# A change to a kernel

A Trainium2 kernel in Tile. Each change is traced through the code before it is run; then its result is given, and at the end why.

## The inputs

From the reference program:

~~~python
D_MODEL = 1024
BATCH = 1
SEQ = 512
DEPTH = 2
CHUNK = 128
N_MIXERS = 2
N_SGU_LAYERS = (DEPTH + 1) // 2
N_RET_LAYERS = DEPTH // 2
EPS = 1e-6
SGU_WIDTH = D_MODEL
SGU_GROUPS = 8
SGU_GROUP_DIM = SGU_WIDTH // SGU_GROUPS
RET_HEADS = 4
RET_QK_DIM = D_MODEL // RET_HEADS
RET_V_DIM = 2 * D_MODEL // RET_HEADS
RET_QK_WIDTH = RET_HEADS * RET_QK_DIM
RET_V_WIDTH = RET_HEADS * RET_V_DIM
RET_IN_WIDTH = 2 * RET_QK_WIDTH + 2 * RET_V_WIDTH
ROPE_BASE = 10000.0
FFN_HIDDEN = -(-8 * D_MODEL // (3 * 256)) * 256
kernel_name = "hybrid_sgu_retention_trunk"
_drawn_inputs = setup_inputs
def setup_inputs(seed: int = 0) -> dict:
    key = jax.random.key(seed)
    ks = jax.random.split(key, 16)
    f32 = jnp.float32
    def nrm(k, shape, scale):
        return jax.random.normal(k, shape, f32) * scale
    na, nb = N_SGU_LAYERS, N_RET_LAYERS
    x = jax.random.normal(ks[0], (BATCH, SEQ, D_MODEL), f32)
    positions = jnp.broadcast_to(jnp.arange(SEQ, dtype=jnp.int32), (BATCH, SEQ))
    return {
        "x": x,
        "positions": positions,
        "mix_norm_g": 1.0 + nrm(ks[1], (DEPTH, D_MODEL), 0.02),
        "ffn_norm_g": 1.0 + nrm(ks[2], (DEPTH, D_MODEL), 0.02),
        "final_norm_g": 1.0 + nrm(ks[3], (D_MODEL,), 0.02),
        "sgu_w_in": nrm(ks[4], (na, D_MODEL, 2 * SGU_WIDTH), D_MODEL ** -0.5),
        "sgu_w_s": nrm(ks[5], (na, SGU_GROUPS, CHUNK, CHUNK), CHUNK ** -0.5),
        "sgu_b_s": 1.0 + nrm(ks[6], (na, SGU_GROUPS, CHUNK), 0.02),
        "sgu_ln_g": 1.0 + nrm(ks[7], (na, SGU_WIDTH), 0.02),
        "sgu_ln_b": nrm(ks[8], (na, SGU_WIDTH), 0.02),
        "sgu_w_out": nrm(ks[9], (na, SGU_WIDTH, D_MODEL), SGU_WIDTH ** -0.5),
        "ret_w_in": nrm(ks[10], (nb, D_MODEL, RET_IN_WIDTH), D_MODEL ** -0.5),
        "ret_gn_g": 1.0 + nrm(ks[11], (nb, RET_V_WIDTH), 0.02),
        "ret_w_out": nrm(ks[12], (nb, RET_V_WIDTH, D_MODEL), RET_V_WIDTH ** -0.5),
        "ffn_w_gu": nrm(ks[13], (DEPTH, D_MODEL, 2 * FFN_HIDDEN), D_MODEL ** -0.5),
        "ffn_w_down": nrm(ks[14], (DEPTH, FFN_HIDDEN, D_MODEL), FFN_HIDDEN ** -0.5),
    }
def setup_inputs(seed=0):
    import zlib
    import numpy as np
    out = dict(_drawn_inputs(seed))
    spreads = {}
    factors = {'ffn_norm_g': 2.939,
     'final_norm_g': 3.003,
     'sgu_b_s': 3.881,
     'sgu_ln_g': 5.808,
     'sgu_ln_b': 6.458,
     'ret_gn_g': 7.015}
    for name, (base, spread) in spreads.items():
        noise = np.random.default_rng([zlib.crc32(name.encode()), seed]).standard_normal(out[name].shape)
        drawn = base * np.exp(spread * noise) if base else spread * noise
        out[name] = __import__('jax').numpy.asarray(drawn.astype(out[name].dtype))
    for name, factor in factors.items():
        out[name] = (out[name] * factor).astype(out[name].dtype)
    return out
~~~

## The kernel

This version passes the check below.

~~~python
from contextlib import ExitStack
import concourse.bass as bass
import concourse.tile as tile
from concourse import mybir
from concourse.masks import make_identity
from concourse._compat import with_exitstack
F32 = mybir.dt.float32
F32R = mybir.dt.float32r
I32 = mybir.dt.int32
AF = mybir.ActivationFunctionType
ALU = mybir.AluOpType
PSUM = bass.MemoryType.PSUM
P = 128
T = 512
D = 1024
NC = T // P
KD = D // P
FF = 2816
KF = FF // P
HEADS = 4
GROUPS = 8
WAKE = 5
PREP = 3
FETCH = 6
N_GEN = 22
N_RAW = 6
N_TMP = 5
EPS = 1e-6
INV2PI = 0.15915494309189535
TWOPI = 6.283185307179586
def inv2pi_parts():
    parts, rest, bit = [], INV2PI_EXACT, 14
    for _ in range(5):
        whole = rest >> (EXACT_BITS - bit)
        parts.append(float(whole) * 2.0 ** -bit)
        rest -= whole << (EXACT_BITS - bit)
        bit += 12
    return parts
EXACT_BITS = 96
INV2PI_EXACT = 0x28BE60DB9391054A7F09D5F4
class Job:
    def __init__(self, fetch=None, prep=None, run=None):
        self.fetch, self.prep, self.run = fetch, prep, run
def pipeline(jobs):
    n = len(jobs)
    weighted = [i for i, j in enumerate(jobs) if j.prep is not None]
    f = p = 0
    done = 0
    for i, job in enumerate(jobs):
        while f < len(weighted) and f < done + FETCH:
            jobs[weighted[f]].fetch()
            f += 1
        while p < len(weighted) and p < done + PREP:
            jobs[weighted[p]].prep()
            p += 1
        if job.prep is not None:
            done += 1
        job.run()
@with_exitstack
def trunk(ctx, tc, x, positions, mix_g, ffn_g, fin_g, sgu_w_in, sgu_w_s, sgu_b_s, sgu_ln_g, sgu_ln_b,
          sgu_w_out, ret_w_in, ret_gn_g, ret_w_out, ffn_w_gu, ffn_w_down, invf, decay, out):
    nc = tc.nc
    const = ctx.enter_context(tc.tile_pool(name="const", bufs=1))
    xpool = ctx.enter_context(tc.tile_pool(name="xpool", bufs=1))
    gen = ctx.enter_context(tc.tile_pool(name="gen", bufs=N_GEN))
    raws = ctx.enter_context(tc.tile_pool(name="raws", bufs=N_RAW))
    tmp = ctx.enter_context(tc.tile_pool(name="tmp", bufs=N_TMP))
    small = ctx.enter_context(tc.tile_pool(name="small", bufs=2))
    psp = ctx.enter_context(tc.tile_pool(name="psp", bufs=4, space=PSUM))
    W2 = 2 * T
    H = T // 2
    def G(name, dtype=F32, shape=(P, 2, T)):
        return gen.tile(list(shape), dtype, tag="g", name=name)
    def RAW(name, dtype=F32, shape=(P, 4, T)):
        return raws.tile(list(shape), dtype, tag="r", name=name)
    def TMP(name):
        return tmp.tile([P, T], F32, tag="t", name=name)
    def PS(name, shape=(P, 2, T)):
        return psp.tile(list(shape), F32, tag="ps", name=name)
    def f32(t):
        return t.bitcast(F32)
    jobs = []
    def captured(*fns):
        n = len(jobs)
        for fn in fns:
            fn()
        new = jobs[n:]
        del jobs[n:]
        units = []
        for j in new:
            if j.prep is not None or not units:
                units.append([j])
            else:
                units[-1].append(j)
        return units
    def merged(a, b):
        i = j = 0
        while i < len(a) or j < len(b):
            if j == len(b) or (i < len(a) and i * len(b) <= j * len(a)):
                jobs.extend(a[i])
                i += 1
            else:
                jobs.extend(b[j])
                j += 1
    def then(fn):
        jobs.append(Job(run=fn))
    late = []
    def late_one():
        if late:
            late.pop(0)()
    ident = const.tile([P, P], F32, name="ident")
    make_identity(nc, ident)
    ones = const.tile([P, P], F32, name="ones")
    nc.gpsimd.memset(ones, 1.0)
    onesr = const.tile([P, P], F32R, name="onesr")
    nc.vector.tensor_copy(onesr, ones)
    nc.scalar.activation(const.tile([P, 1], F32, name="first"), ones[:, 0:1], AF.Gelu_apprx_tanh)
    wake = PS("wake")
    for _ in range(WAKE):
        nc.tensor.matmul(wake[:, 0, 0:P], ones, ones, start=True, stop=True)
    rows_in = {}
    def load_rows(queue, name, *srcs):
        n = sum(w.shape[0] * w.shape[1] for w in srcs) // P
        rows_in[name] = const.tile([n, P], F32, name=f"{name}_rows")
        r = 0
        for w in srcs:
            k = w.shape[0] * w.shape[1] // P
            queue.dma_start(rows_in[name][r:r + k], w.rearrange("l (m p) -> (l m) p", p=P))
            r += k
    def rows_to_cols(name):
        n = rows_in[name].shape[0]
        ps = PS(f"{name}_ps")
        nc.tensor.transpose(ps[:, 0, 0:n], rows_in[name], ident[0:n, 0:n])
        cols = const.tile([P, n], F32, name=f"{name}_cols")
        nc.vector.tensor_copy(cols, ps[:, 0, 0:n])
        return lambda m: cols[:, m:m + 1]
    def fetch_tile(name, w, k0, nk, slices):
        wr = G(f"wr_{name}")
        c = 0
        for c0, n in slices:
            src = w[k0 * P:(k0 + nk) * P, c0:c0 + n].rearrange("(a p) n -> p a n", p=P)
            nc.sync.dma_start(wr[:, 0:nk, c:c + n], src)
            c += n
        return wr
    def split(src, name, nk=2, cols=None):
        wh, wl = G(f"wh_{name}", F32R), G(f"wl_{name}", F32R)
        h, l, s = wh[:, 0:nk, :], wl[:, 0:nk, :], src[:, 0:nk, :]
        if cols is None:
            nc.scalar.activation(h, s, AF.Copy)
            nc.vector.tensor_tensor(l, s, f32(h), ALU.subtract)
        else:
            for a in range(nk):
                nc.scalar.activation(h[:, a, :], s[:, a, :], AF.Copy, scale=cols[a])
                nc.vector.scalar_tensor_tensor(l[:, a, :], s[:, a, :], cols[a], f32(h[:, a, :]), ALU.mult, ALU.subtract)
        return wh, wl
    class Weights:
        def __init__(self, name, w, k0, slices, col_of=None):
            self.name, self.w, self.k0, self.slices = name, w, k0, slices
            self.cols = None if col_of is None else [col_of(k0 + a) for a in range(2)]
        def fetch(self):
            self.raw = fetch_tile(self.name, self.w, self.k0, 2, self.slices)
        def prep(self):
            self.h, self.l = split(self.raw, self.name, 2, self.cols)
    def three(o, ah, al, bh, bl, start, stop):
        nc.tensor.matmul(o, ah, bh, start=start, stop=False, skip_group_check=True)
        nc.tensor.matmul(o, ah, bl, start=False, stop=False, skip_group_check=True)
        nc.tensor.matmul(o, al, bh, start=False, stop=stop, skip_group_check=True)
    XH = xpool.tile([P, KD, T], F32R, name="XH")
    XL = xpool.tile([P, KD, T], F32R, name="XL")
    X = xpool.tile([P, NC, D], F32, name="X")
    def project_t(name, w, slices, evac, col_of=None, halves=False, mid=None):
        ws = [Weights(f"{name}_{kp}", w, 2 * kp, slices, col_of) for kp in range(KD // 2)]
        ps = []
        def run(kp, t0, t1):
            if not ps:
                ps.extend(PS(f"ps_{name}_{i}") for i in range(2))
            for m in range(4):
                o = ps[m // 2][:, m % 2, t0:t1]
                for a in range(2):
                    k = 2 * kp + a
                    sl = slice(m * P, (m + 1) * P)
                    first = k == 0 and (t1 == T)
                    three(o, ws[kp].h[:, a, sl], ws[kp].l[:, a, sl], XH[:, k, t0:t1], XL[:, k, t0:t1],
                          first, k == KD - 1)
        for kp in range(KD // 2):
            if halves:
                jobs.append(Job(ws[kp].fetch, ws[kp].prep, lambda kp=kp: run(kp, H, T)))
                if kp in (0, 2):
                    then(late_one)
            else:
                jobs.append(Job(ws[kp].fetch, ws[kp].prep, lambda kp=kp: run(kp, 0, T)))
            if mid and kp in mid:
                then(mid[kp])
        if halves:
            for kp in range(KD // 2):
                then(lambda kp=kp: run(kp, 0, H))
                if mid and ("h", kp) in mid:
                    then(mid["h", kp])
        then(lambda: evac(ps))
    def project_n(name, w, slices, evac, col_of=None):
        ws = [Weights(f"{name}_{kp}", w, 2 * kp, slices, col_of) for kp in range(KD // 2)]
        ps = []
        def run(kp):
            if not ps:
                ps.extend(PS(f"ps_{name}_{i}") for i in range(2))
            for c in range(NC):
                natural_step(ps[c // 2][:, c % 2, :], c, kp, (ws[kp].h, ws[kp].l))
        for kp in range(KD // 2):
            jobs.append(Job(ws[kp].fetch, ws[kp].prep, lambda kp=kp: run(kp)))
        then(lambda: evac(ps))
    def natural_step(o, c, kp, w):
        wh, wl = w
        for a in range(2):
            k = 2 * kp + a
            sl = slice(c * P, (c + 1) * P)
            three(o, XH[:, k, sl], XL[:, k, sl], wh[:, a, :], wl[:, a, :], k == 0, k == KD - 1)
    PRODUCTS = ("P1", "P7", "P6", "Q4", "P5", "P2", "P3")
    def seven(name, w, r0, np_, c1, c2, A, evac, mid=None):
        steps = [(s, min(2, np_ - s)) for s in range(0, np_, 2)]
        raw = {}
        parts = {}
        acc = {}
        def load(key, i, j, s, nk):
            raw[key, s] = fetch_tile(f"{name}_{key}_{s}", w, r0 + i * np_ + s, nk, ((c1, T) if j == 0 else (c2, T),))
        def fetch(p, s, nk):
            if p == "P1":
                load("b11", 0, 0, s, nk)
            elif p == "P7":
                load("b12", 0, 1, s, nk)
                load("t", 1, 1, s, nk)
            elif p == "Q4":
                load("b21", 1, 0, s, nk)
            elif p == "P2":
                load("b21", 1, 0, s, nk)
            elif p == "P3":
                load("b22", 1, 1, s, nk)
        def add(dst, other, s, nk):
            d, o = raw[dst, s][:, 0:nk, :], raw[other, s][:, 0:nk, :]
            nc.vector.tensor_tensor(d, d, o, ALU.add)
        def prep(p, s, nk):
            use = {"P1": "b11", "P7": "t", "P6": "t", "Q4": "t", "P5": "b12", "P2": "b21", "P3": "b22"}[p]
            extra = {"P7": "b12", "P6": "b11", "Q4": "b21", "P5": "b11"}.get(p)
            if extra:
                add(use, extra, s, nk)
            parts[p, s] = split(raw[use, s], f"{name}_{p}_{s}", nk)
        chain = {"P1": "X", "P7": "Y", "P6": "X", "Q4": "Y", "P5": "X", "P2": "Z", "P3": "X"}
        opens = ("P1", "P7", "P2")
        closes = ("Q4", "P2", "P3")
        def matmuls(p, s, nk, c):
            o = acc[chain[p]]
            ah, al = A(p)
            wh, wl = parts[p, s]
            cs = slice(c * P, (c + 1) * P)
            for a in range(nk):
                k = s + a
                three(o[:, c, :], ah[:, k, cs], al[:, k, cs], wh[:, a, :], wl[:, a, :],
                      p in opens and k == 0, p in closes and k == np_ - 1)
        def run(p, s, nk):
            if p in opens and s == 0:
                acc[chain[p]] = PS(f"{chain[p]}_{name}")
            last = p == PRODUCTS[-1]
            if s == 0:
                i = PRODUCTS.index(p)
                for q in PRODUCTS[i:i + 3]:
                    A(q)
            if not last:
                for c in range(2):
                    matmuls(p, s, nk, c)
            elif s + nk == np_:
                for c in range(2):
                    for s_, nk_ in steps:
                        matmuls(p, s_, nk_, c)
                    if c == 0:
                        late_one()
                        late_one()
                    evac(p, acc, c)
                return
            if s + nk == np_:
                evac(p, acc, None)
                if mid and p in mid:
                    mid[p]()
        for p in PRODUCTS:
            for s, nk in steps:
                jobs.append(Job(lambda p=p, s=s, nk=nk: fetch(p, s, nk),
                                lambda p=p, s=s, nk=nk: prep(p, s, nk),
                                lambda p=p, s=s, nk=nk: run(p, s, nk)))
    def combos(name, raw, np_):
        made = {}
        sums = {}
        def quarter(i, j):
            return raw[j][:, 0:np_, i * H:(i + 1) * H]
        def new(n, dtype=F32):
            return G(f"{name}_{n}", dtype, (P, 4, H))[:, 0:np_, :]
        def summed(n, a, b, op, dst=None):
            sums[n] = new(n) if dst is None else sums[dst]
            nc.vector.tensor_tensor(sums[n], a, b, op)
        def A(p):
            if p in made:
                return made[p]
            sign = 1.0
            if p == "P1":
                src = quarter(0, 0)
            elif p == "P7":
                summed("S3", quarter(0, 0), quarter(1, 0), ALU.subtract)
                src = sums["S3"]
            elif p == "P6":
                summed("S1", quarter(1, 0), quarter(1, 1), ALU.subtract)
                summed("S2", sums["S1"], quarter(0, 0), ALU.subtract)
                src = sums["S2"]
            elif p == "Q4":
                src = quarter(1, 1)
            elif p == "P5":
                src, sign = sums["S1"], -1.0
            elif p == "P2":
                src = quarter(0, 1)
            else:
                summed("S4", sums["S2"], quarter(0, 1), ALU.add, "S2")
                src, sign = sums["S4"], -1.0
            h, l = new(f"{p}h", F32R), new(f"{p}l", F32R)
            if sign == 1.0:
                nc.scalar.activation(h, src, AF.Copy)
                nc.vector.tensor_tensor(l, src, f32(h), ALU.subtract)
            else:
                nc.scalar.activation(h, src, AF.Copy, scale=sign)
                nc.vector.scalar_tensor_tensor(l, src, sign, f32(h), ALU.mult, ALU.subtract)
            made[p] = (h, l)
            return made[p]
        return A
    def into_x(p, acc, c):
        def plus(i, j, ps, op):
            q = X[:, 2 * i:2 * i + 2, j * T:(j + 1) * T]
            nc.vector.tensor_tensor(q, q, ps, op)
        if p == "P1":
            plus(0, 0, acc["X"], ALU.add)
        elif p == "P7":
            plus(1, 1, acc["Y"], ALU.subtract)
        elif p == "P6":
            plus(1, 0, acc["X"], ALU.add)
        elif p == "Q4":
            plus(1, 0, acc["Y"], ALU.add)
        elif p == "P5":
            plus(1, 1, acc["X"], ALU.subtract)
        elif p == "P2":
            plus(0, 0, acc["Z"], ALU.add)
        elif c == 1:
            plus(0, 1, acc["X"], ALU.subtract)
    def last_rows(name, w, k0, raws, ready):
        where = [(r, a) for r, (get, n) in enumerate(raws) for a in range(n)]
        kt = len(where)
        hl = {}
        ps = {}
        def left(r):
            if r not in hl:
                get, n = raws[r]
                h, l = RAW(f"{name}_h{r}", F32R), RAW(f"{name}_l{r}", F32R)
                for a in range(0, n, 2):
                    v = slice(a, min(a + 2, n))
                    nc.scalar.activation(h[:, v, :], get()[:, v, :], AF.Copy)
                    nc.vector.tensor_tensor(l[:, v, :], get()[:, v, :], f32(h[:, v, :]), ALU.subtract)
                hl[r] = h, l
            return hl[r]
        ws = {(kp, j): Weights(f"{name}_{kp}_{j}", w, k0 + 2 * kp, ((j * T, T),), None)
              for kp in range(kt // 2) for j in range(2)}
        def step(kp, j, c):
            if c not in ps:
                ps[c] = PS(f"ps_{name}_{c}")
            for a in range(2):
                k = 2 * kp + a
                r, i = where[k]
                h, l = left(r)
                cs = slice(c * P, (c + 1) * P)
                wt = ws[kp, j]
                three(ps[c][:, j, :], h[:, i, cs], l[:, i, cs], wt.h[:, a, :], wt.l[:, a, :], k == 0, k == kt - 1)
        n_all = kt // 2 - 2
        for kp in range(n_all):
            for j in range(2):
                t = ws[kp, j]
                jobs.append(Job(t.fetch, t.prep, lambda kp=kp, j=j: [step(kp, j, c) for c in (3, 2, 1, 0)]))
        norm = chunk_norm(name, ready)
        def chunk(c, kps, js):
            for j in js:
                for kp in kps:
                    step(kp, j, c)
        ends = list(range(n_all, kt // 2))
        for j in range(2):
            for kp in ends:
                t = ws[kp, j]
                jobs.append(Job(t.fetch, t.prep, lambda kp=kp, j=j: step(kp, j, 3)))
        then(lambda: norm(3, ps[3]))
        for c in (2, 1, 0):
            then(lambda c=c: chunk(c, ends, (0,)))
            if c < 2:
                then(late_one)
            then(lambda c=c: chunk(c, ends, (1,)))
            then(lambda c=c: norm(c, ps[c]))
        return left
    def rsqrt_cols(src, n, scale, name):
        a = small.tile([P, n], F32, tag="ra", name=f"ra_{name}")
        nc.vector.tensor_scalar(a, src, scale, EPS, ALU.mult, ALU.add)
        return rsqrt_of(a, n, name)
    def rsqrt_of(a, n, name):
        i = small.tile([P, n], I32, tag="ri", name=f"ri_{name}")
        nc.vector.tensor_scalar(i, a.bitcast(I32), 1, None, ALU.logical_shift_right)
        y = small.tile([P, n], F32, tag="ry", name=f"ry_{name}", bufs=4)
        nc.vector.tensor_scalar(y.bitcast(I32), i, -1.0, float(0x5F3759DF), ALU.mult, ALU.add)
        for s in range(3):
            t = small.tile([P, n], F32, tag="rt", name=f"rt_{name}_{s}")
            nc.vector.tensor_tensor(t, y, y, ALU.mult)
            u = small.tile([P, n], F32, tag="ru", name=f"ru_{name}_{s}")
            nc.vector.scalar_tensor_tensor(u, t, -0.5, a, ALU.mult, ALU.mult)
            z = small.tile([P, n], F32, tag="ry", name=f"ry_{name}_{s}", bufs=4)
            nc.vector.scalar_tensor_tensor(z, u, 1.5, y, ALU.add, ALU.mult)
            y = z
        return y
    def rows_of(cols, dst, name):
        ch = small.tile([P, NC], F32R, tag="ch", name=f"ch_{name}")
        nc.vector.tensor_copy(ch, cols)
        cl = small.tile([P, NC], F32R, tag="cl", name=f"cl_{name}")
        nc.vector.tensor_tensor(cl, cols, f32(ch), ALU.subtract)
        ps = PS(f"rp_{name}")
        for i, part in enumerate((ch, cl)):
            dg = tmp.tile([P, NC, P], F32R, tag="t", name=f"dg{i}_{name}")
            nc.vector.tensor_tensor(
                dg, ident[:, None, :].to_broadcast([P, NC, P]), f32(part)[:, :, None].to_broadcast([P, NC, P]), ALU.mult)
            nc.tensor.matmul(ps[:, 0, :], onesr, dg.rearrange("p c t -> p (c t)"), start=(i == 0), stop=(i == 1))
        nc.vector.tensor_copy(dst, ps[:, 0, :])
    def gain_tile(name, g):
        t = G(name, F32, (P, D))
        nc.sync.dma_start(t, g.to_broadcast([P, D]))
        return t
    def chunk_norm(name, ready):
        ss = small.tile([P, NC], F32, tag="ss", name=f"ss_{name}")
        def norm(c, ps):
            xc = X[:, c, :]
            nc.vector.tensor_tensor(xc, xc, ps.rearrange("p j n -> p (j n)"), ALU.add)
            sq = G(f"sq_{name}_{c}", F32, (P, D))
            nc.scalar.activation(sq, xc, AF.Square, accum_out=ss[:, c:c + 1])
            ready(c, norm_factor(ss[:, c:c + 1], f"{name}_{c}"))
        return norm
    def norm_factor(ss, name):
        a, root, r, u, t, z = (small.tile([P, 1], F32, tag=f"nf{i}", name=f"nf{i}_{name}") for i in range(6))
        nc.vector.tensor_scalar(a, ss, 1.0 / D, EPS, ALU.mult, ALU.add)
        nc.scalar.activation(root, a, AF.Sqrt)
        nc.vector.reciprocal(r, root)
        nc.vector.scalar_tensor_tensor(u, r, -0.5, a, ALU.mult, ALU.mult)
        nc.vector.tensor_tensor(t, u, r, ALU.mult)
        nc.vector.scalar_tensor_tensor(z, t, 1.5, r, ALU.add, ALU.mult)
        return z
    def turn(c, src, name):
        ps = PS(f"xT_{name}_{c}", (P, KD, P))
        for k in range(KD):
            nc.tensor.transpose(ps[:, k, :], src[:, k * P:(k + 1) * P], ident)
        cs = slice(c * P, (c + 1) * P)
        nc.scalar.activation(XH[:, :, cs], ps, AF.Copy)
        nc.vector.tensor_tensor(XL[:, :, cs], ps, f32(XH[:, :, cs]), ALU.subtract)
        return ps
    def normed(name, g, more=None):
        gt = []
        def ready(c, r):
            if not gt:
                gt.append(gain_tile(f"g_{name}", g))
            xs = G(f"xs_{name}_{c}", F32, (P, D))
            nc.vector.scalar_tensor_tensor(xs, X[:, c, :], r, gt[0], ALU.mult, ALU.mult)
            def turn_late():
                ps = turn(c, xs, name)
                if more is not None:
                    more(c, ps)
            late.append(turn_late)
        return ready
    ss2 = small.tile([P, NC], F32, tag="ss2", name="ss2", bufs=1)
    w_in = sgu_w_in[0]
    def load_x(c):
        for j in range(2):
            nc.sync.dma_start(X[:, c, j * T:(j + 1) * T], x[c * P:(c + 1) * P, j * T:(j + 1) * T])
    def square_in(c):
        sq = G(f"xq{c}", F32, (P, D))
        if c == 0:
            nc.vector.scalar_tensor_tensor(sq, X[:, c, :], 1.0, X[:, c, :], ALU.mult, ALU.mult, accum_out=ss2[:, c:c + 1])
        else:
            nc.scalar.activation(sq, X[:, c, :], AF.Square, accum_out=ss2[:, c:c + 1])
    load_rows(nc.gpsimd, "mix0", mix_g[0:1])
    load_x(0)
    v0w = [None] * NC
    wr = G("wr_v0_0")
    for a in range(2):
        nc.sync.dma_start(wr[:, a, :], w_in[a * P:(a + 1) * P, D:D + T])
    mix0_col = rows_to_cols("mix0")
    turn(0, X[:, 0, :], "in")
    vps = [PS(f"ps_v0_{i}") for i in range(2)]
    for i in range(NC):
        if i > 0:
            wr = fetch_tile(f"v0_{i}", w_in, 2 * i, 2, ((D, T),))
        if i + 1 < NC:
            load_x(i + 1)
        v0w[i] = split(wr, f"v0_{i}", 2, [mix0_col(2 * i + a) for a in range(2)])
        for c in range(i):
            natural_step(vps[c // 2][:, c % 2, :], c, i, v0w[i])
        for kp in range(i + 1):
            natural_step(vps[i // 2][:, i % 2, :], i, kp, v0w[kp])
        square_in(i)
        if i + 1 < NC:
            turn(i + 1, X[:, i + 1, :], "in")
    rc = rsqrt_cols(ss2, NC, 1.0 / D, "n0")
    v = [[None, None] for _ in range(2)]
    st = [small.tile([P, 2, nc.vector.BN_STATS_DIM], F32, tag=f"bn{c}", name=f"bn{c}", bufs=1) for c in range(NC)]
    def activate_v(j, ps):
        for i in range(2):
            v[i][j] = G(f"v{i}_{j}")
            for a in range(2):
                c = 2 * i + a
                nc.scalar.activation(v[i][j][:, a, :], ps[i][:, a, :], AF.Gelu_apprx_tanh, scale=rc[:, c:c + 1])
                nc.vector.bn_stats(st[c][:, j, :], v[i][j][:, a, :])
    activate_v(0, vps)
    load_rows(nc.gpsimd, "gains", ret_gn_g, sgu_ln_g, sgu_ln_b)
    gain_col = rows_to_cols("gains")
    def gn_col(m):
        return gain_col(m)
    def lng_col(g):
        return gain_col(16 + g)
    def lnb_col(g):
        return gain_col(24 + g)
    wst = G("wst", F32, (P, GROUPS, P))
    add_b = G("add_b", F32, (P, GROUPS, P))
    wsn = G("wsn", F32, (P, GROUPS, P))
    nc.sync.dma_start(wsn, sgu_w_s[0].rearrange("g t s -> t g s"))
    nc.sync.dma_start(add_b, sgu_b_s.to_broadcast([1, GROUPS, P]).rearrange("l g t -> l (g t)").to_broadcast([P, GROUPS * P]).rearrange("p (g t) -> p g t", t=P)
                      if False else sgu_b_s.rearrange("l g t -> l (g t)").to_broadcast([P, GROUPS * P]))
    R = G("R0")[:, 0, :]
    def prepare_mix():
        ps = PS("wsT", (P, GROUPS, P))
        for g in range(GROUPS):
            nc.tensor.transpose(ps[:, g, :], wsn[:, g, :], ident)
        nc.vector.tensor_copy(wst, ps)
        nc.gpsimd.affine_select(
            out=wst, in_=wst, compare_op=ALU.is_ge, fill=0.0, base=0,
            pattern=[[0, GROUPS], [1, P]], channel_multiplier=-1)
    def prepare_bias():
        ps = PS("rowsum", (P, GROUPS, P))
        for j in range(2):
            nc.tensor.matmul(ps[:, 4 * j:4 * j + 4, :], ones, wst[:, 4 * j:4 * j + 4, :], start=True, stop=True)
        for g in range(GROUPS):
            nc.vector.scalar_tensor_tensor(add_b[:, g, :], ps[:, g, :], lnb_col(g), add_b[:, g, :], ALU.mult, ALU.add)
    def normalize_v():
        mv = small.tile([P, NC, 2], F32, tag="mv", name="mv", bufs=1)
        for c in range(NC):
            nc.vector.bn_aggr(mv[:, c, :], st[c].rearrange("p j s -> p (j s)"))
        rs = rsqrt_cols(mv[:, :, 1], NC, 1.0, "ln")
        for j in range(2):
            for c in range(NC):
                vc = v[c // 2][j][:, c % 2, :]
                nc.vector.tensor_scalar(vc, vc, mv[:, c, 0:1], rs[:, c:c + 1], ALU.subtract, ALU.mult)
    def after_v1(ps):
        rows_of(rc, R, "n0")
        activate_v(1, ps)
        normalize_v()
        prepare_mix()
    project_n("v1", w_in, ((D + T, T),), after_v1, mix0_col)
    mx = [None] * KD
    yraw = [None, None]
    def gate_u(j, ps):
        yraw[j] = RAW(f"y{j}")
        for i in range(4):
            g = 4 * j + i
            t = TMP(f"ur{g}")
            nc.vector.tensor_tensor(t, ps[i // 2][:, i % 2, :], R, ALU.mult)
            u = TMP(f"u{g}")
            nc.scalar.activation(u, t, AF.Gelu_apprx_tanh)
            nc.vector.tensor_tensor(yraw[j][:, i, :], u, mx[g // 2][:, g % 2, :], ALU.mult)
    def mix(j):
        for i in range(4):
            g = 4 * j + i
            if i % 2 == 0:
                ps = PS(f"mix{g}")
                mx[g // 2] = G(f"mx{g}")
            for c in range(NC):
                nc.tensor.matmul(ps[:, i % 2, c * P:(c + 1) * P], v[c // 2][j][:, c % 2, i * P:(i + 1) * P], wst[:, g, :],
                                 start=True, stop=True)
            nc.vector.scalar_tensor_tensor(
                mx[g // 2][:, g % 2, :].rearrange("p (c t) -> p c t", t=P), ps[:, i % 2, :].rearrange("p (c t) -> p c t", t=P),
                lng_col(g), add_b[:, None, g, :].to_broadcast([P, NC, P]), ALU.mult, ALU.add)
    def after_u0(ps):
        prepare_bias()
        mix(0)
        gate_u(0, ps)
    def after_u1(ps):
        mix(1)
        gate_u(1, ps)
    project_t("u0", w_in, ((0, T),), after_u0, mix0_col)
    project_t("u1", w_in, ((T, T),), after_u1, mix0_col)
    last_rows("so", sgu_w_out[0], 0, [(lambda j=j: yraw[j], 4) for j in range(2)], normed("f0", ffn_g[0:1]))
    cos_t = [None]
    sin_t = [None]
    CS = const.tile([P, 2, T], F32, name="CS")
    def rotary_tables():
        pos = tmp.tile([P, T], I32, tag="t", name="pos")
        nc.sync.dma_start(pos, positions.to_broadcast([P, T]))
        inv = const.tile([P, 1], F32, name="inv")
        nc.sync.dma_start(inv, invf)
        posf = TMP("posf")
        nc.vector.tensor_copy(posf, pos)
        ang = TMP("ang")
        nc.vector.tensor_scalar(ang, posf, inv, None, ALU.mult)
        ahl = G("ahl")
        ah, al = ahl[:, 0, :], ahl[:, 1, :]
        nc.vector.tensor_copy(ah.bitcast(F32R), ang)
        nc.vector.tensor_tensor(al, ang, ah, ALU.subtract)
        yield
        parts = inv2pi_parts()
        n_terms = [0]
        def frac(t, o):
            n_terms[0] += 1
            n = tmp.tile([P, T], I32, tag="t", name=f"turn{n_terms[0]}")
            nc.vector.tensor_copy(n, t)
            nc.vector.tensor_tensor(o, t, n, ALU.subtract)
            return o
        def times(t, part, plus=None):
            n_terms[0] += 1
            o = TMP(f"turns{n_terms[0]}")
            if plus is None:
                nc.vector.tensor_scalar(o, t, part, None, ALU.mult)
            else:
                nc.vector.scalar_tensor_tensor(o, t, part, plus, ALU.mult, ALU.add)
            return o
        low = times(ah, parts[4])
        low = times(al, parts[3], low)
        low = times(ah, parts[3], low)
        total = G("turns")[:, 0, :]
        nc.vector.scalar_tensor_tensor(total, al, parts[2], low, ALU.mult, ALU.add)
        yield
        for t, part in ((ah, parts[2]), (al, parts[1]), (ah, parts[1]), (al, parts[0]), (ah, parts[0])):
            f = times(t, part)
            f = frac(f, TMP(f"frac{n_terms[0]}"))
            s = TMP(f"sum{n_terms[0]}")
            nc.vector.tensor_tensor(s, total, f, ALU.add)
            frac(s, total)
            yield
        quarter = TMP("quarter")
        nc.vector.tensor_scalar(quarter, total, 0.25, None, ALU.add)
        quarter = frac(quarter, TMP("quarter_turns"))
        nc.scalar.activation(CS[:, 1, :], total, AF.Sin, scale=TWOPI)
        nc.scalar.activation(CS[:, 0, :], quarter, AF.Sin, scale=TWOPI)
    def feed_forward(l, ready, extra=None):
        w = ffn_w_gu[l]
        hraw = [[None, None] for _ in range(3)]
        def where(k):
            seg = min(k // 8, 2)
            return seg, (k - 8 * seg) // 4, k % 4
        def group(j):
            def evac(ps):
                if extra is not None:
                    extra(j)
                sl = G(f"silu{l}_{j}")
                nc.scalar.activation(sl, ps[0], AF.Silu)
                seg, half, pos = where(2 * j)
                if pos == 0:
                    hraw[seg][half] = RAW(f"h{l}_{seg}_{half}")
                nc.vector.tensor_tensor(hraw[seg][half][:, pos:pos + 2, :], sl, ps[1], ALU.mult)
            project_t(f"gu{l}_{j}", w, ((j * 2 * P, 2 * P), (FF + j * 2 * P, 2 * P)), evac, halves=(j == 0))
        def down(i):
            seven(f"dn{l}_{i}", ffn_w_down[l], 8 * i, 4, 0, T, A[i], into_x)
        A = [combos(f"h{l}_{i}", hraw[i], 4) for i in range(2)]
        for j in range(4):
            group(j)
        for i, js in ((0, range(4, 8)), (1, range(8, 11))):
            then(lambda i=i: A[i]("P1"))
            merged(captured(*(lambda j=j: group(j) for j in js)), captured(lambda: down(i)))
        last_rows(f"dn{l}_2", ffn_w_down[l], 16, [(lambda: hraw[2][0], 4), (lambda: hraw[2][1], 2)], ready)
    rsum = {}
    SH = {}
    XR = [None, None]
    def retention_in(c, ps):
        if XR[0] is None:
            for j in range(2):
                XR[j] = RAW(f"xr{j}")
        cs = slice(c * P, (c + 1) * P)
        for j in range(2):
            nc.scalar.activation(XR[j][:, :, cs], ps[:, 4 * j:4 * j + 4, :], AF.Copy)
    rotary = rotary_tables()
    feed_forward(0, normed("r", mix_g[1:2], retention_in), lambda j: next(rotary, None))
    def xA():
        made = {}
        def q(T_, i, j):
            return T_[:, 4 * j:4 * j + 4, i * H:(i + 1) * H]
        def qr(i, j):
            return XR[j][:, :, i * H:(i + 1) * H]
        def pair(n, src, sign):
            hl = RAW(f"x{n}", F32R, (P, 2, 4, H))
            h, l = hl[:, 0], hl[:, 1]
            nc.scalar.activation(h, src, AF.Copy, scale=sign)
            nc.vector.scalar_tensor_tensor(l, src, sign, f32(h), ALU.mult, ALU.subtract)
            return h, l
        s1 = []
        def A(p):
            if p in made:
                return made[p]
            if p in ("P1", "P2", "Q4"):
                i, j = {"P1": (0, 0), "P2": (0, 1), "Q4": (1, 1)}[p]
                made[p] = q(XH, i, j), q(XL, i, j)
            elif p == "P7":
                s3 = G("xS3", F32, (P, 4, H))
                nc.vector.tensor_tensor(s3, qr(0, 0), qr(1, 0), ALU.subtract)
                made[p] = pair(p, s3, 1.0)
            elif p == "P5":
                s1.append(G("xS1", F32, (P, 4, H)))
                nc.vector.tensor_tensor(s1[0], qr(1, 0), qr(1, 1), ALU.subtract)
                made[p] = pair(p, s1[0], -1.0)
            elif p == "P6":
                A("P5")
                nc.vector.tensor_tensor(s1[0], s1[0], qr(0, 0), ALU.subtract)
                made[p] = pair(p, s1[0], 1.0)
            else:
                A("P6")
                nc.vector.tensor_tensor(s1[0], s1[0], qr(0, 1), ALU.add)
                made[p] = pair(p, s1[0], -1.0)
            return made[p]
        return A
    xparts = xA()
    rw = ret_w_in[0]
    zraw = [[None, None] for _ in range(2)]
    def rotate(ps, name):
        cb = CS[:, 0:1, :].to_broadcast([P, 2, T])
        sb = CS[:, 1:2, :].to_broadcast([P, 2, T])
        tc_, ts_ = G(f"tc_{name}"), G(f"ts_{name}")
        nc.vector.tensor_tensor(tc_, ps, cb, ALU.mult)
        nc.vector.tensor_tensor(ts_, ps, sb, ALU.mult)
        nc.vector.tensor_tensor(tc_[:, 0, :], tc_[:, 0, :], ts_[:, 1, :], ALU.subtract)
        nc.vector.tensor_tensor(tc_[:, 1, :], tc_[:, 1, :], ts_[:, 0, :], ALU.add)
        h, l = G(f"{name}h", F32R), G(f"{name}l", F32R)
        nc.scalar.activation(h, tc_, AF.Copy)
        nc.vector.tensor_tensor(l, tc_, f32(h), ALU.subtract)
        return h, l
    OFF = (0, 512, 896, 1152)
    def head(hd):
        st_ = {}
        def after_qk(ps):
            dec = TMP(f"dec{hd}")
            nc.sync.dma_start(dec, decay[hd])
            qh, ql = rotate(ps[0], f"q{hd}")
            kh, kl = rotate(ps[1], f"k{hd}")
            st_["qk"] = dec, qh, ql, kh, kl
            st_["s"] = [const.tile([P, 5 * H], F32R, tag=n, name=f"{n}{hd}") for n in ("sh", "sl")]
        def scores(i):
            dec, qh, ql, kh, kl = st_["qk"]
            sh, sl = st_["s"]
            t0, n = i * P, T - i * P
            if i % 2 == 0:
                st_["sc"] = PS(f"sc{hd}_{i}")
            o = st_["sc"][:, i % 2, 0:n]
            ss_ = slice(i * P, (i + 1) * P)
            for d in range(2):
                three(o, kh[:, d, ss_], kl[:, d, ss_], qh[:, d, t0:T], ql[:, d, t0:T], d == 0, d == 1)
            s = TMP(f"s{hd}_{i}")
            nc.vector.tensor_tensor(s[:, 0:n], o, dec[:, 0:n], ALU.mult)
            h, l = sh[:, OFF[i]:OFF[i] + n], sl[:, OFF[i]:OFF[i] + n]
            nc.scalar.activation(h, s[:, 0:n], AF.Copy)
            nc.vector.tensor_tensor(l, s[:, 0:n], f32(h), ALU.subtract)
        def evac(p, acc, c):
            if p == "P1":
                st_["s1"] = G(f"s1_{hd}")
                nc.scalar.activation(st_["s1"], acc["X"], AF.Copy)
            elif p == "P7":
                st_["y7"] = G(f"y7_{hd}")
                nc.scalar.activation(st_["y7"], acc["Y"], AF.Copy)
            elif p == "P6":
                st_["u2"] = G(f"u2_{hd}")
                nc.scalar.activation(st_["u2"], acc["X"], AF.Copy)
            elif p in ("Q4", "P2"):
                i = 1 if p == "Q4" else 0
                r = st_["u2" if i else "s1"]
                nc.vector.tensor_tensor(r, r, acc["Y" if i else "Z"], ALU.add)
                h, l = G(f"vh{hd}_{i}", F32R), G(f"vl{hd}_{i}", F32R)
                nc.scalar.activation(h, r, AF.Copy)
                nc.vector.tensor_tensor(l, r, f32(h), ALU.subtract)
                st_["v", i] = h, l
            elif p == "P5":
                nc.vector.tensor_tensor(st_["y7"], st_["y7"], acc["X"], ALU.add)
                st_["g", 1] = G(f"sg{hd}_1")
                nc.scalar.activation(st_["g", 1], st_["y7"], AF.Silu, scale=-1.0)
            else:
                if c == 0:
                    st_["g", 0] = G(f"sg{hd}_0")
                nc.scalar.activation(st_["g", 0][:, c, :], acc["X"][:, c, :], AF.Silu, scale=-1.0)
        def values():
            sh, sl = st_["s"]
            ss = small.tile([P, NC], F32, tag="oss", name=f"oss{hd}")
            o = [None, None]
            for i in (1, 0):
                o = PS(f"pv{hd}_{i}")
                for a in (1, 0):
                    t = 2 * i + a
                    for b in range(t + 1):
                        vh, vl = st_["v", b // 2]
                        c0 = OFF[b] + (t - b) * P
                        three(o[:, a, :], sh[:, c0:c0 + P], sl[:, c0:c0 + P], vh[:, b % 2, :], vl[:, b % 2, :], b == 0, b == t)
                    sq = TMP(f"osq{hd}_{t}")
                    nc.scalar.activation(sq, o[:, a, :], AF.Square, accum_out=ss[:, t:t + 1])
                ro = rsqrt_cols(ss[:, 2 * i:2 * i + 2], 2, 1.0 / T, f"o{hd}_{i}")
                for a in range(2):
                    g = st_["g", i][:, a, :]
                    nc.vector.scalar_tensor_tensor(g, o[:, a, :], ro[:, a:a + 1], g, ALU.mult, ALU.mult)
        def turn_z():
            zr = zraw[hd // 2]
            zr[hd % 2] = RAW(f"z{hd}")
            for i in (1, 0):
                ps = PS(f"zT{hd}_{i}", (P, 4, H))
                for m in range(4):
                    for a in range(2):
                        nc.tensor.transpose(ps[:, m, a * P:(a + 1) * P], st_["g", i][:, a, m * P:(m + 1) * P], ident)
                for m in range(4):
                    nc.scalar.activation(zr[hd % 2][:, m, i * H:(i + 1) * H], ps[:, m, :], AF.Copy, scale=gn_col(4 * hd + m))
        def first(mid):
            project_t(f"qk{hd}", rw, ((hd * 256, 256), (D + hd * 256, 256)), after_qk, halves=(hd == 0), mid=mid)
        def second(mid=None):
            seven(f"vg{hd}", rw, 0, 4, 2 * D + hd * T, 4 * D + hd * T, xparts, evac,
                  {"P6": lambda: (scores(0), scores(1)), "Q4": lambda: (scores(2), scores(3)), **(mid or {})})
            if hd < 3:
                then(values)
        return first, second, turn_z, values
    outA = combos("z0", zraw[0], 4)
    heads = [head(hd) for hd in range(HEADS)]
    for hd, (first, second, turn_z, values) in enumerate(heads):
        if hd == 0:
            first({3: lambda: xparts("P5"), ("h", 0): lambda: xparts("P7"), ("h", 1): lambda: xparts("P6"),
                   ("h", 3): lambda: xparts("P3")})
        else:
            first({2: heads[hd - 1][2]} if hd < 3 else None)
        if hd == 3:
            second({"P2": heads[2][2]})
        else:
            second()
    seven("ro0", ret_w_out[0], 0, 4, 0, T, outA, into_x, {"P7": heads[3][3], "P2": heads[3][2]})
    last_rows("ro1", ret_w_out[0], 8, [(lambda j=j: zraw[1][j], 4) for j in range(2)], normed("f1", ffn_g[1:2]))
    fin = []
    def finish(c, r):
        if not fin:
            fin.append(gain_tile("g_fin", fin_g[None, :]))
        o = G(f"o{c}", F32, (P, D))
        nc.vector.scalar_tensor_tensor(o, X[:, c, :], r, fin[0], ALU.mult, ALU.mult)
        nc.sync.dma_start(out[c * P:(c + 1) * P, :], o)
    feed_forward(1, finish)
    pipeline(jobs)
_INS = ["x", "positions", "mix_norm_g", "ffn_norm_g", "final_norm_g", "sgu_w_in", "sgu_w_s", "sgu_b_s", "sgu_ln_g",
        "sgu_ln_b", "sgu_w_out", "ret_w_in", "ret_gn_g", "ret_w_out", "ffn_w_gu", "ffn_w_down"]
def _constants():
    import numpy as np
    half = 128
    invf = (1.0 / (10000.0 ** (np.arange(half) / half))).astype(np.float32).reshape(half, 1)
    log_gamma = np.log1p(-(2.0 ** (-5.0 - np.arange(HEADS)))).astype(np.float32).astype(np.float64)
    diff = (np.arange(T)[None, :] - np.arange(P)[:, None]).astype(np.float64)
    table = np.where(diff >= 0, np.exp(log_gamma[:, None, None] * np.maximum(diff, 0.0)), 0.0) / 16.0
    return {"invf": invf, "decay": table.astype(np.float32)}
def kernel(**inputs):
    import numpy as np
    import concourse.bacc as bacc
    from concourse.bass_utils import run_bass_kernel_spmd
    nc = bacc.Bacc("TRN2", target_bir_lowering=False, num_devices=1, dynamic_dma_scratch_size=2048)
    arrays = {n: np.ascontiguousarray(inputs[n]) for n in _INS}
    arrays["x"] = arrays["x"].reshape(T, D)
    arrays |= _constants()
    arrays = {f"in_{n}": a for n, a in arrays.items()}
    args = [nc.dram_tensor(n, a.shape, mybir.dt.from_np(a.dtype), kind="ExternalInput").ap() for n, a in arrays.items()]
    args.append(nc.dram_tensor("out_0", (T, D), F32, kind="ExternalOutput").ap())
    with tile.TileContext(nc, schedule_with_timeline_sim=True) as tc:
        trunk(tc, *args)
    r = run_bass_kernel_spmd(nc, [arrays], core_ids=[0])
    return np.asarray(r.results[0]["out_0"]).reshape(1, T, D)
~~~

## The check

Each version is built for the chip and then run in the instruction-level simulator with its race detector on. The run must end, and the outputs must be finite and agree with the reference within bounds. A version can fail by a data race, a semaphore race, a deadlock, NaN or inf, wrong values, a read of memory that it has not written, or a refusal by the build. The simulator fills memory that was never written with NaN and refuses most reads of bytes that still belong to an earlier tile. Tile gives a tile its slot at its first write; tiles of one tag take their slots in the order in which the code first writes them, while other ready work may be reordered; a deadlock over slots is found when the kernel is built.

## Change 1, to the kernel above

~~~diff
--- before.py
+++ after.py
@@ -215,16 +215,27 @@
             sl = slice(c * P, (c + 1) * P)
             three(o, XH[:, k, sl], XL[:, k, sl], wh[:, a, :], wl[:, a, :], k == 0, k == KD - 1)
     PRODUCTS = ("P1", "P7", "P6", "Q4", "P5", "P2", "P3")
-    def seven(name, w, r0, np_, c1, c2, A, evac, mid=None):
+    def seven(name, w, r0, np_, c1, c2, A, evac, mid=None, dma_sums=False):
         steps = [(s, min(2, np_ - s)) for s in range(0, np_, 2)]
         raw = {}
         parts = {}
         acc = {}
         def load(key, i, j, s, nk):
             raw[key, s] = fetch_tile(f"{name}_{key}_{s}", w, r0 + i * np_ + s, nk, ((c1, T) if j == 0 else (c2, T),))
+        def onto(key, i, j, s, nk):
+            c0 = c1 if j == 0 else c2
+            k0 = r0 + i * np_ + s
+            src = w[k0 * P:(k0 + nk) * P, c0:c0 + T].rearrange("(a p) n -> p a n", p=P)
+            nc.gpsimd.dma_start(raw[key, s][:, 0:nk, :], src, accum_op=ALU.add)
         def fetch(p, s, nk):
             if p == "P1":
                 load("b11", 0, 0, s, nk)
+            elif p == "P7" and dma_sums:
+                load("t", 1, 1, s, nk)
+                onto("t", 0, 1, s, nk)
+            elif p == "P5" and dma_sums:
+                load("b12", 0, 1, s, nk)
+                onto("b12", 0, 0, s, nk)
             elif p == "P7":
                 load("b12", 0, 1, s, nk)
                 load("t", 1, 1, s, nk)
@@ -240,7 +251,7 @@
         def prep(p, s, nk):
             use = {"P1": "b11", "P7": "t", "P6": "t", "Q4": "t", "P5": "b12", "P2": "b21", "P3": "b22"}[p]
             extra = {"P7": "b12", "P6": "b11", "Q4": "b21", "P5": "b11"}.get(p)
-            if extra:
+            if extra and not (dma_sums and p in ("P7", "P5")):
                 add(use, extra, s, nk)
             parts[p, s] = split(raw[use, s], f"{name}_{p}_{s}", nk)
         chain = {"P1": "X", "P7": "Y", "P6": "X", "Q4": "Y", "P5": "X", "P2": "Z", "P3": "X"}
@@ -344,7 +355,7 @@
             plus(0, 0, acc["Z"], ALU.add)
         elif c == 1:
             plus(0, 1, acc["X"], ALU.subtract)
-    def last_rows(name, w, k0, raws, ready):
+    def last_rows(name, w, k0, raws, ready, mid=None):
         where = [(r, a) for r, (get, n) in enumerate(raws) for a in range(n)]
         kt = len(where)
         hl = {}
@@ -376,6 +387,8 @@
             for j in range(2):
                 t = ws[kp, j]
                 jobs.append(Job(t.fetch, t.prep, lambda kp=kp, j=j: [step(kp, j, c) for c in (3, 2, 1, 0)]))
+                if mid and 2 * kp + j in mid:
+                    then(mid[2 * kp + j])
         norm = chunk_norm(name, ready)
         def chunk(c, kps, js):
             for j in js:
@@ -812,9 +825,8 @@
             project_t(f"qk{hd}", rw, ((hd * 256, 256), (D + hd * 256, 256)), after_qk, halves=(hd == 0), mid=mid)
         def second(mid=None):
             seven(f"vg{hd}", rw, 0, 4, 2 * D + hd * T, 4 * D + hd * T, xparts, evac,
-                  {"P6": lambda: (scores(0), scores(1)), "Q4": lambda: (scores(2), scores(3)), **(mid or {})})
-            if hd < 3:
-                then(values)
+                  {"Q4": lambda: (scores(0), scores(1)), "P5": lambda: (scores(2), scores(3)), **(mid or {})}, dma_sums=True)
+            then(values)
         return first, second, turn_z, values
     outA = combos("z0", zraw[0], 4)
     heads = [head(hd) for hd in range(HEADS)]
@@ -822,14 +834,15 @@
         if hd == 0:
             first({3: lambda: xparts("P5"), ("h", 0): lambda: xparts("P7"), ("h", 1): lambda: xparts("P6"),
                    ("h", 3): lambda: xparts("P3")})
+        elif hd < 3:
+            first({2: heads[hd - 1][2]})
         else:
-            first({2: heads[hd - 1][2]} if hd < 3 else None)
-        if hd == 3:
-            second({"P2": heads[2][2]})
-        else:
-            second()
-    seven("ro0", ret_w_out[0], 0, 4, 0, T, outA, into_x, {"P7": heads[3][3], "P2": heads[3][2]})
-    last_rows("ro1", ret_w_out[0], 8, [(lambda j=j: zraw[1][j], 4) for j in range(2)], normed("f1", ffn_g[1:2]))
+            then(lambda: outA("P1"))
+            merged(captured(lambda: first({2: heads[2][2]})),
+                   captured(lambda: seven("ro0", ret_w_out[0], 0, 4, 0, T, outA, into_x, dma_sums=True)))
+        second()
+    last_rows("ro1", ret_w_out[0], 8, [(lambda j=j: zraw[1][j], 4) for j in range(2)], normed("f1", ffn_g[1:2]),
+              {0: heads[3][2]})
     fin = []
     def finish(c, r):
         if not fin:
~~~

### Trace

1. The hunks, in order.
 - `seven` gains `dma_sums` and `onto`, a GpSimd-queue DMA with `accum_op=ALU.add` into `raw[key, s]`, a pool `gen` tile (tag `g`, 22 slots). With the flag, P7's fetch fills `t` twice, and P5's fetch fills `b12` twice.
 - `prep` skips `add` for P7 and P5 under the flag.
 - `last_rows` gains `mid`; after the job with index `2 * kp + j` it appends `then(mid[...])`.
 - `second` moves `scores` from P6/Q4 to Q4/P5, sets `dma_sums=True`, and always appends `values`.
 - The head loop: for head 3, `first` is merged with `seven("ro0", ...)`, and `second` comes after. `turn_z` of head 2 moves into `first` of head 3; `turn_z` of head 3 moves into `last_rows("ro1", ...)` at key 0. Tags touched include `ps` (4 slots), `g`, `r` (6 slots).

2. Are the DMA sums the same operands? Before, P7 did `t = b22 + b12`; now `load("t", 1, 1)` brings B22 and `onto("t", 0, 1)` adds B12. P6 still adds `b11`, Q4 adds `b21`. Before, P5 did `b12 = b12 + b11`; now `load("b12", 0, 1)` and `onto("b12", 0, 0)` give B12 + B11. `c0 = c1 if j == 0 else c2` and `k0 = r0 + i * np_ + s` match `load`. Values agree.

3. Is `onto` legal and ordered? The Trainium skill (DMA: Bandwidth & Descriptors) places per-element accumulate on SWDGE, issued from GpSimd, and both sides are float32, so no cast. It warns that an accumulate beside another access of the same bytes loses data unless the earlier DMA's semaphore is awaited. Here the load is on `nc.sync` and the accumulate on `nc.gpsimd`, both writing the same tile `raw[key, s]`; Tile tracks that write-after-write and generates the wait. Each destination element is named once. This closes. How many descriptors the `dynamic_dma_scratch_size=2048` setting admits is not in the printed lines.

4. Does anything read a tile that is no longer loaded? Under the flag `b12` is absent at P7, and `prep("P7")` uses `t` only, with `add` skipped. `P6` reads `raw["b11", s]` from P1, `Q4` reads `raw["b21", s]` from its own fetch, `P5` reads `b12` from its own fetch. Fetches run ahead in job order and before the matching prep, so each key exists. `down` keeps the default `False`. This closes.

5. Do the moved `scores` still precede their readers? `st_["sc"]` takes one `ps` slot. After Q4's evac, Y is read for the last time and X is open: X plus one score tile is 2 of 4. After P5: X plus one, again 2. `values` reads `sh`, `sl` after `second`, which contains both score calls. This closes.

6. The merge for head 3. `first` gives 4 units (unit 2 carries `turn_z` of head 2, unit 3 carries `after_qk`); `ro0` gives 14. The rule `i * len(b) <= j * len(a)`, here `14 i <= 4 j`, gives a0, b0-b3, a1, b4-b6, a2, b7-b10, a3, b11-b13. `ro0` units: P1 b0-b1, P7 b2-b3, P6 b4-b5, Q4 b6-b7, P5 b8-b9, P2 b10-b11, P3 b12-b13.

7. `ps` slots at a2: two for qk3, X and Y for `ro0`, so 4. `turn_z` of head 2 then wants `zT2_1`. Does that lock? Y's last writes are the Q4 matmuls of b7, later in the code, followed by `plus(1, 0, acc["Y"], ALU.add)`. Those need no new `ps` tile, read `outA("Q4")` from `zraw[0]`, and use weights prepared ahead (`done + PREP` reaches b7 and b8 before a2 runs). Nothing in them depends on `zraw[1][0]`. That work is ready and may be reordered ahead of the transposes, so Y frees, `zT2_1` takes its slot, then `zT2_0`. Z at b10 follows. Tight, but not a cycle.

8. Are inputs of `ro0` present? `zraw[0][0]` is written by `turn_z` of head 0 inside `first` of head 1, `zraw[0][1]` inside `first` of head 2. `outA("P1")` comes after both. `values` of head 2 runs at the end of `second` of head 2, before `turn_z` of head 2. Closes.

9. Now `last_rows("ro1", ...)` with `{0: heads[3][2]}`. `heads[3]` is `(first, second, turn_z, values)`, so index 2 is `turn_z`. `raws` has two entries of 4, so `kt = 8`, `n_all = 8 // 2 - 2 = 2`, `ends = [2, 3]`. Job 0 (kp 0, j 0) runs `[step(kp, j, c) for c in (3, 2, 1, 0)]`. Each `step` does `if c not in ps: ps[c] = PS(f"ps_{name}_{c}")` and writes it at once through `three`. After job 0, `ps[3]`, `ps[2]`, `ps[1]` and `ps[0]` are all first-written: four tiles of tag `ps`.

10. `psp` has `bufs=4`. So all four slots (8 banks) belong to `ro1` when the next job is `mid[0]`, `turn_z` of head 3: `ps = PS(f"zT{hd}_{i}", (P, 4, H))`, a fifth tile, first written by `nc.tensor.transpose`. By the order rule it comes after the four, so it needs one of them released. Can one be released first, as Y was in step 7?

11. `ps[3]` is released after `norm(3, ps[3])`, which follows the `ends` steps for chunk 3. Those have k = 4..7, so `where[k]` gives r = 1, and `left(1)` reads `get()` = `zraw[1][1]`. That tile is `zr[hd % 2] = RAW(f"z{hd}")` for head 3, filled only by `nc.scalar.activation(zr[hd % 2][:, m, ...], ps[:, m, :], ...)`, whose input is the `zT3` PSUM tile. `ps[2]`, `ps[1]`, `ps[0]` likewise close only through `chunk(c, ends, ...)` with r = 1, and then `norm(c, ps[c])`.

12. So `zT3_1` waits for a slot of `ro1`; every `ro1` tile waits for its r = 1 matmuls; those wait for `left(1)`; that waits for `z3`; that waits for `zT3_1`. No reordering breaks it, since each link is a data dependency or the fixed order of the tag. Could the `zT3` tiles be first written before `ps[0]`? The code writes all four `ro1` tiles in job 0's `run`, before the `then`. In the old code `turn_z` of head 3 ran at `ro0`'s P2, with X at most open beside it, so the question did not arise.

13. Remaining: `left(0)` reads `z2`, which exists, so the four `ro1` tiles really are taken. RAW use does not alter the cycle.

14. Weighing: the DMA accumulates, moved scores and the merge close; the `zT3_1` cycle over the four `ps` slots holds on every schedule and is met when the kernel is built. The forecast is a deadlock over PSUM slots in `last_rows("ro1", ...)`.

Verdict before the run: it deadlocks (chance of passing: 3 in 100).

### Result

The version deadlocked.

~~~text
DeadlockException: Deadlock detected!
Tile zT3_1_6630 (needed by I-6631, InstMatmult from kernel.py::821) is waiting for a slot of tag 'ps' of pool 'psp' (bufs=4); all of that tag's slots are held by ps_ro1_0_6616, ps_ro1_1_6609, ps_ro1_2_6602, ps_ro1_3_6589.
If the tiles on a line above must be live at the same time, raise bufs= for their tag or give some of them another tag.
  line 876, in kernel: with tile.TileContext(nc, schedule_with_timeline_sim=True) as tc:
~~~

## Trying a fix

Steps 9 to 12 found it: `ps_ro1_3` to `ps_ro1_0` hold all four slots of tag `ps` in pool `psp`, and `zT3_1`, needed by I-6631, is the fifth tile. A repair must let `turn_z` of head 3 write its tiles before the first `ro1` job.

~~~diff
--- before.py
+++ after.py
@@ -842,6 +842,6 @@
                    captured(lambda: seven("ro0", ret_w_out[0], 0, 4, 0, T, outA, into_x, dma_sums=True)))
         second()
-    last_rows("ro1", ret_w_out[0], 8, [(lambda j=j: zraw[1][j], 4) for j in range(2)], normed("f1", ffn_g[1:2]),
-              {0: heads[3][2]})
+    then(heads[3][2])
+    last_rows("ro1", ret_w_out[0], 8, [(lambda j=j: zraw[1][j], 4) for j in range(2)], normed("f1", ffn_g[1:2]))
     fin = []
     def finish(c, r):
~~~

After `values` of head 3, `zT3_1` and `zT3_0` wait only for `vg3` or `pv3` tiles, which close without `ro1`. Tag `r` holds four x pairs, `z1` and `z2`; `ro0` has finished with `z1`, so `z3` gets a slot, and the x pairs then leave four for the `ro1` halves. The remaining risk is what the build stop hid: later `g` slots, and the GpSimd accumulates with `dynamic_dma_scratch_size=2048`. The slot argument weighs more. Chance of passing: 80 in 100.

The patched version passed the check.

The run confirms that both `zT3` tiles get slots ahead of `ro1`; it used the simulator, not a chip. The word "must" above is too strict: a repair could also leave one slot of tag `ps` free of `ro1` tiles until both `zT3` tiles have been written and read. The patch cures the fault and keeps the merge, the moved `scores` and the DMA sums. It gives up placing `turn_z` of head 3 between `ro1` jobs. The parameter `mid` of `last_rows` now has no caller and could go. No run tested the change's hunks one by one.

## Why change 1 failed

The deciding rule is the one stated under "The check": tiles of one tag are first written in the order in which the code writes them. With `bufs=4`, a fifth tile placed after four holders that need its result closes a cycle. Before the change, `turn_z` of head 3 ran at the `"P2"` of `ro0`, ahead of every `ps_ro1` tile, and the slots it needed came free without `z3`.

On a chip. The build stops while the instructions are being ordered, so no program exists and nothing reaches a chip.

The trace in hindsight. Steps 9 to 12 decided it. Step 12's clause "with X at most open beside it" holds in the order of the code. In the original kernel `turn_z` ran after `evac("P2")` of `ro0`: X, opened at P1, stays in use until P3, and Z has just been read for the last time by `plus(0, 0, acc["Z"], ALU.add)`. Its slot comes free when that read ends, without `z3`. The other numbers recount: `n_all` is 2, the merge gives 4 units against 14, and four slots are taken at a2. Step 3 left the scratch size open; the patched version keeps `dma_sums=True` for `ro0` and the heads and passes, which settles it for this check. It also keeps the merge, so the tight slot count of step 7 does not lock.

To carry over. When a job that allocates from a tag, in PSUM or in SBUF, is moved into a phase that already holds all of that tag's slots, check whether any holder can finish without that job's output; if none can, the build finds a cycle.
